# A change to a kernel

A Trainium2 kernel in Tile for eight cores. Each change is traced through the code before it is run; then its result is given, and at the end why.

## The inputs

From the reference program:

~~~python
D_MODEL = 2048
BATCH = 1
SEQ = 512
DEPTH = 1
HG_HEADS = 8
HG_DK = 128
HG_DV = 128
HG_WIDTH = HG_HEADS * HG_DK
HG_CHUNK = 64
AT_HEADS = 16
AT_KV_HEADS = 4
AT_HEAD_DIM = 64
AT_GROUP = AT_HEADS // AT_KV_HEADS
AT_WIDTH = AT_HEADS * AT_HEAD_DIM
KV_WIDTH = AT_KV_HEADS * AT_HEAD_DIM
WINDOW = 128
BLOCK = 128
N_BUCKETS = 32
MAX_EXACT = N_BUCKETS // 2
MAX_DISTANCE = 128
D_FF = 4 * D_MODEL
N_BRANCH = 2
EPS = 1e-6
NEG_INF = -1e30
IN_WIDTH = 4 * HG_WIDTH + AT_WIDTH + 2 * KV_WIDTH + N_BRANCH * D_MODEL
IN_OFFSETS = (
    HG_WIDTH,
    2 * HG_WIDTH,
    3 * HG_WIDTH,
    4 * HG_WIDTH,
    4 * HG_WIDTH + AT_WIDTH,
    4 * HG_WIDTH + AT_WIDTH + KV_WIDTH,
    4 * HG_WIDTH + AT_WIDTH + 2 * KV_WIDTH,
    4 * HG_WIDTH + AT_WIDTH + 2 * KV_WIDTH + D_MODEL,
)
kernel_name = "hgrn2_swa_sink_gated_hybrid_block"
_first_inputs = setup_float32
_narrow_inputs = setup_float32
~~~

The reference program's inputs, by name, type and shape, before any split over the cores:

~~~text
x: bfloat16 [1, 512, 2048]
c: bfloat16 [1, 2048]
w_ada: bfloat16 [1, 2048, 12288]
b_ada: bfloat16 [1, 12288]
norm1_g: bfloat16 [1, 2048]
norm2_g: bfloat16 [1, 2048]
w_in: bfloat16 [1, 2048, 9728]
hg_lb_logits: bfloat16 [2, 1024]
hg_out_norm_g: bfloat16 [1, 128]
q_norm_g: bfloat16 [1, 64]
k_norm_g: bfloat16 [1, 64]
attn_sinks: bfloat16 [1, 16]
rel_bias_table: bfloat16 [32, 16]
w_branch_hg: bfloat16 [1, 1024, 2048]
w_branch_attn: bfloat16 [1, 1024, 2048]
w_out: bfloat16 [1, 2048, 2048]
w_ff1: bfloat16 [1, 2048, 8192]
w_ff2: bfloat16 [1, 8192, 2048]
~~~

## The kernel

This version passes the check below. Parts that the changes do not touch are left out, as marked.

~~~python
import contextlib
import math
import numpy as np
import concourse.bass as bass
from concourse import mybir
A = mybir.AluOpType
F = mybir.ActivationFunctionType
X = mybir.AxisListType.X
bf = mybir.dt.bfloat16
f32 = mybir.dt.float32
u16 = mybir.dt.uint16
G = [list(range(8))]
NEG = -1e30
K = 1024
def input_shard_spec():
    return {}
def _bucket(n):
    if n < 16:
        return n
    v = np.float32(np.log(np.float32(n) / np.float32(16))) / np.float32(math.log(8.0))
    return min(16 + int(np.float32(v) * np.float32(16)), 31)
def _constants():
    onehot = np.zeros((33, 384), np.float32)
    onehot[32, :] = NEG
    for m in range(1, 129):
        onehot[_bucket(128 - m), m] = 1.0
        onehot[32, m] = 0.0
    s = np.arange(128)[:, None] % 64
    c = np.arange(64)[None, :]
    mask = (c >= s).astype(np.uint16)
    mask = np.repeat(mask[:, None, :], 4, axis=1).reshape(128, 256)
    return onehot, mask
def kernel(tc, ins, outs):
# ... lines 34 to 49 left out
    def gate(dma, other, why):
        tc.add_manual_dep(
            dma.ins,
            other.ins.name,
            mybir.DependencyInfo(mybir.DependencyClass.Sync, mybir.DependencyReason.DATA),
            reason=why,
        )
    es = contextlib.ExitStack()
    with es:
# ... lines 59 to 61 left out
        ps = es.enter_context(tc.psum_pool(name="ps", bufs=1))
        dr = es.enter_context(tc.tile_pool(name="dr", bufs=1, space=bass.MemoryType.DRAM))
        def mm_t(name):
            return ps.tile([128, 512], f32, name=name, tag="mm", bufs=2)
        def aux_t(name, shape=(128, 512), dt=f32):
            return ps.tile(list(shape), dt, name=name, tag="aux", bufs=2)
        def duo_t(name, shape, dt=f32):
            return ps.tile(list(shape), dt, name=name, tag="duo", bufs=2)
# ... lines 70 to 72 left out
        xs = big.tile([64, 2048], bf, name="xs", offset=136 * K)
        nc.sync.dma_start(out=xs[:], in_=x_d[bass.ds(pid * 64, 64), :])
        smp = cst.tile([16, 128], bf, name="smp")
        nc.scalar.dma_start(out=smp[:], in_=ins["c"][0].rearrange("(a p) -> a p", p=128))
        pid_v = nc.vector.partition_id()
        ident = cst.tile([128, 128], bf, name="ident")
        nc.scalar.dma_start(out=ident[:], in_=c_ident[:])
        tabf = cst.tile([33, 2], bf, name="tabf")
        nc.gpsimd.memset(tabf[:], 1.0)
        sinkb = cst.tile([128, 2], bf, name="sinkb")
        onehot = cst.tile([33, 384], bf, name="onehot")
        nc.scalar.dma_start(out=onehot[:], in_=c_onehot[:])
        ada1 = [big.tile([128, 2, 2, 1024], bf, name=f"ada1{h}", offset=(72 + 8 * h) * K) for h in range(2)]
        def load_ada1(h, j):
            return nc.sync.dma_start(
                out=ada1[h][:, :, j],
                in_=w_ada_d[:, bass.ds(pid * 2, 2), j * 2048 + h * 1024 : j * 2048 + h * 1024 + 1024],
            )
        for j in range(2):
            load_ada1(0, j)
        wp3 = big.tile([128, 16, 512], bf, name="wp3", offset=48 * K)
        def load_wp3(e, hh):
            ks = slice(hh * 8, hh * 8 + 8)
            return nc.sync.dma_start(
                out=wp3[:, ks, e * 256 : e * 256 + 256],
                in_=w_in_d[:, ks, bass.ds(c256 + 5632 + e * 2048, 256)],
            )
        load_wp3(0, 0)
        nc.sync.dma_start(out=tabf[0:32, :], in_=ins["rel_bias_table"][:, bass.ds(pid * 2, 2)])
        smb = cst.tile([48, 128], bf, name="smb")
        nc.sync.dma_start(out=smb[0:32, :], in_=b_ada_d[0:2].rearrange("j (a p) -> (j a) p", p=128))
        nc.sync.dma_start(out=smb[32:48, :], in_=ins["norm1_g"][0].rearrange("(a p) -> a p", p=128))
        smq = cst.tile([5, 128], bf, name="smq")
        nc.sync.dma_start(out=smq[0:2, :], in_=ins["hg_lb_logits"][:, bass.ds(c128, 128)])
        smo = cst.tile([14, 128], bf, name="smo")
        def load_gains():
            ds = [nc.scalar.dma_start(out=smq[2:3, :], in_=ins["hg_out_norm_g"][:, :])]
            for i, nm in enumerate(("q_norm_g", "k_norm_g")):
                d = nc.scalar.dma_start(
                    out=smq[3 + i : 4 + i, :].rearrange("a (o b) -> a o b", o=2),
                    in_=ins[nm][:, :].rearrange("a (o b) -> a o b", o=1).broadcast_to((1, 2, 64)),
                )
                ds.append(d)
            for d in ds:
                gate(d, sq_op, "norm first")
        def load_small():
            nc.sync.dma_start(
                out=smo[0:2, :], in_=ins["norm2_g"][0][bass.ds(c256, 256)].rearrange("(a p) -> a p", p=128)
            )
            for i in range(2):
                nc.sync.dma_start(
                    out=smo[2 + i * 6 : 8 + i * 6, :], in_=b_ada_d[:, bass.ds(c256 + i * 128, 128)]
                )
        maskt = cst.tile([128, 4, 64], u16, name="maskt")
        reset = big.tile([128, 8, 64], f32, name="reset", offset=88 * K)
        nc.gpsimd.memset(reset[:], 1.0)
        nc.gpsimd.memset(reset[:, :, 0:1], 0.0)
        mhalf = cst.tile([128, 12], f32, name="mhalf")
        nc.gpsimd.memset(mhalf[:], -0.5)
        zer = cst.tile([128, 32], bf, name="zer")
        nc.gpsimd.memset(zer[:], 0.0)
        q4 = big.tile([128, 4, 2, 128], bf, name="q4", offset=155 * K)
        nc.vector.memset(q4[:], 0.0)
        kk = big.tile([128, 4, 2, 128], bf, name="kk", offset=157 * K)
        nc.vector.memset(kk[:], 0.0)
        scT = big.tile([128, 4, 128], bf, name="scT", offset=159 * K)
        nc.vector.memset(scT[:], 0.0)
        hX = big.tile([128, 2, 8, 8, 64], bf, name="hX", offset=0)
        hT = big.tile([128, 16, 512], bf, name="hT", offset=16 * K)
        aG = [big.tile([128, 8, 16], f32, name=f"aG{h}", offset=152 * K + 512 * h) for h in range(2)]
        wp1 = big.tile([128, 16, 256], bf, name="wp1", offset=64 * K)
        kgroups = ((0, 4), (4, 8), (8, 12), (12, 16))
        def load_wp1(a, b, after):
            for co, base in ((128, 1024), (0, 0)):
                d = nc.sync.dma_start(out=wp1[:, a:b, co : co + 128], in_=w_in_d[:, a:b, bass.ds(c128 + base, 128)])
                gate(d, after, "weights after the gathers")
        with tc.collective(
            replica_groups=G, shared_outs=[hX[:], aG[0][:], aG[1][:]], sems=4, stream="a"
        ) as cc:
            ssq1 = cst.tile([64, 2], f32, name="ssq1")
            rst1 = cst.tile([64, 1], f32, name="rst1")
            sq = big.tile([64, 2048], bf, name="sq", offset=140 * K)
            csig = cst.tile([16, 128], f32, name="csig")
            cact = cst.tile([16, 128], bf, name="cact")
# ... lines 157 to 164 left out
            pcb = ps.tile([128, 64], bf, name="pcb", tag="mm", bufs=2)
            nc.tensor.transpose(pcb[:, 0:16], cact[:], ident[0:16, 0:16])
            cT = cst.tile([128, 18], bf, name="cT")
# ... lines 168 to 173 left out
            ms = tmp.tile([64, 1], f32, name="ms", tag="ms")
            nc.vector.tensor_scalar(ms[:], ssq1[:, 0:1], ssq1[:, 1:2], 1e-6, A.add, A.add)
            gate(nc.gpsimd.tensor_tensor(rst1[:], ms[:], mhalf[0:64, 0:1], A.pow), cact_op, "modulation first")
            xn = big.tile([64, 2048], bf, name="xn", offset=144 * K)
            xT = big.tile([128, 2, 8, 64], bf, name="xT", offset=148 * K)
# ... lines 179 to 191 left out
            def send_a(h, dst):
                aS = cst.tile([128, 16], f32, name=f"aS{h}")
                cp = nc.vector.tensor_copy(aS[:], dst[:, 0:16])
                n = cc.remote_dma_broadcast_einops(
                    aG[h][:], aS[:], remote_sem=cc.sems[2 + h], repeat="R p e -> S p R e"
                )
                cc.wait_inc(cc.sems[2 + h], n, acquire=[aG[h][:]])
                return cp
            def send_x(q):
                n = cc.remote_dma_broadcast_einops(
                    hX[:, q], xT[:, q], remote_sem=cc.sems[q], repeat="R p k f -> S p R k f"
                )
                trig = cc.last_trigger
                cc.wait_inc(cc.sems[q], n, acquire=[hX[:, q]])
                return trig
            def norm_x(q):
                xo_ = nc.vector.tensor_scalar(
                    xn[:, q * 1024 : q * 1024 + 1024], xs[:, q * 1024 : q * 1024 + 1024], rst1[:], None, A.mult
                )
                pt = aux_t("pt", (128, 8, 64), bf)
                for i in range(8):
                    o = (q * 8 + i) * 128
                    last = nc.tensor.transpose(pt[:, i], xn[:, o : o + 128], ident[0:64, 0:64])
                cp = nc.scalar.copy(xT[:, q], pt[:])
                return xo_, last, cp
            pada = mm_t("pada")
            last_g = gemv_rows(pada, 0, 0)[1]
            warm = aux_t("warm")
            def keep_warm(count, after):
                for i in range(count):
                    op = nc.tensor.matmul(
                        warm[:], ident[:], kk[:, 0:2].rearrange("p a b c -> p (a b c)"), start=True, stop=True
                    )
                    gate(op, after, "keeps the clock up until the gathers land")
            last_pt = norm_x(0)[1]
            gate(gemv_rows(pada, 0, 1)[0], last_pt, "token transposes first")
# ... lines 228 to 230 left out
            psm = ps.tile([128, 64], bf, name="psm", tag="mm", bufs=2)
            gate(nc.tensor.transpose(psm[:, 0:48], smb[:], ident[0:48, 0:48]), last_pt, "token transposes first")
            smT = cst.tile([128, 48], f32, name="smT")
            nc.vector.tensor_copy(smT[:], psm[:, 0:48])
            def b_col(j, i):
                n = 2 + i * 6 + j
                return smO[:, n : n + 1]
# ... lines 238 to 250 left out
            rbx = big.tile([128, 2, 6, 128], bf, name="rbx", offset=166 * K)
            nc.gpsimd.memset(rbx[:, :, 0], NEG)
            eds = []
            for hh in range(2):
                tb = tmp.tile([33, 128], bf, name="tb", tag="wk2", bufs=4)
# ... lines 256 to 260 left out
                et = tmp.tile([128, 384], bf, name="et", tag="wk", bufs=3)
                nc.scalar.copy(et[:], pe[:, 0:384])
                ed = dr.tile([128, 384], bf, name=f"ed{hh}")
                eds.append((ed, et))
            keep_warm(6, last_pe)
            for j in range(2):
                gate(load_ada1(1, j), cpA, "after the first gather")
            for a, b in kgroups[:2]:
                load_wp1(a, b, cpA)
            mod = cst.tile([128, 2, 2, 8], f32, name="mod")
            def modulation(h):
                red = tmp.tile([128, 16], f32, name="red", tag="red")
                nc.vector.tensor_reduce(red[:], aG[h][:].rearrange("p r e -> p e r"), X, A.add)
                bv = smT[:, 0:32].rearrange("p (j m) -> p j m", j=2)[:, :, h * 8 : h * 8 + 8]
                nc.vector.tensor_tensor(mod[:, h], red[:].rearrange("p (j m) -> p j m", j=2), bv, A.add)
                nc.vector.scalar_tensor_tensor(
                    mod[:, h, 1], mod[:, h, 1], 1.0, smT[:, 32 + h * 8 : 40 + h * 8], A.add, A.mult
                )
            def modulate(h):
                for k in range(8):
                    op = nc.vector.tensor_scalar(
                        hT[:, h * 8 + k].rearrange("p (r f) -> p r f", r=8),
                        hX[:, h, :, k],
                        mod[:, h, 1, k : k + 1],
                        mod[:, h, 0, k : k + 1],
                        A.mult,
                        A.add,
                    )
                return op
# ... lines 290 to 302 left out
            cpB = send_a(1, padb)
            gate(send_x(1), cpB, "first half and its weights go ahead")
            modulation(1)
            last_h = modulate(1)
        for a, b in ((8, 10), (10, 12), (12, 16)):
            load_wp1(a, b, cpB)
        wp2 = big.tile([128, 16, 448], bf, name="wp2", offset=32 * K)
        kvo = pid * 256 - (pid // 2) * 448 + 5120
        wada = {}
        def load_ada(nm, j, off):
            w = big.tile([128, 16, 256], bf, name="wada_" + nm, offset=off * K)
            d = nc.sync.dma_start(out=w[:], in_=w_ada_d[:, :, bass.ds(c256 + j * 2048, 256)])
            wada[nm] = w
            return d
        for a, b in ((0, 2), (2, 4)) + kgroups[1:]:
            if a == 8:
                mk = nc.sync.dma_start(out=maskt[:], in_=c_mask[:].rearrange("p (a b) -> p a b", a=4))
                gate(mk, cpB, "weights first")
                d = nc.sync.dma_start(
                    out=sinkb[:], in_=ins["attn_sinks"][0:1, bass.ds(pid * 2, 2)].broadcast_to((128, 2))
                )
                gate(d, cpB, "weights first")
                for ed, et in eds:
                    gate(nc.sync.dma_start(out=ed[:], in_=et[:]), cpB, "weights first")
            for co, wd, base in (
                (0, 128, c128 + 2048),
                (128, 128, c128 + 3072),
                (256, 128, c128 + 4096),
                (384, 64, kvo),
            ):
                nc.sync.dma_start(out=wp2[:, a:b, co : co + wd], in_=w_in_d[:, a:b, bass.ds(base, wd)])
        for hh in range(2):
            band = eds[hh][0][:].rearrange("p f -> (p f)")[0 : 128 * 383].rearrange("(p f) -> p f", f=383)
            nc.sync.dma_start(out=rbx[:, hh, 2:4].rearrange("p a b -> p (a b)"), in_=band[:, 0:256])
        load_wp3(0, 1)
        load_wp3(1, 0)
        wbr = big.tile([128, 2, 8, 256], bf, name="wbr", offset=88 * K)
        wout = big.tile([128, 16, 256], bf, name="wout", offset=96 * K)
        xo = cst.tile([128, 4, 256], bf, name="xo")
        def load_late(after):
            gate(load_ada("sc2", 4, 144), after, "weights after the gathers")
            load_small()
            nc.sync.dma_start(out=wbr[:, 0], in_=w_bh_d[:, :, bass.ds(c256, 256)])
            nc.sync.dma_start(out=wbr[:, 1], in_=w_ba_d[:, :, bass.ds(c256, 256)])
            nc.sync.dma_start(out=wout[:], in_=w_out_d[:, :, bass.ds(c256, 256)])
            nc.sync.dma_start(
                out=xo[:], in_=x_d.rearrange("(t p) d -> p t d", p=128)[:, :, bass.ds(c256, 256)]
            )
            load_ada("sh2", 3, 136)
        kvG = [big.tile([128, 8, 2, 64], bf, name=f"kvG{b}", offset=(136 + 2 * b) * K) for b in range(2)]
        kvS = cst.tile([128, 2, 2, 64], bf, name="kvS")
        kvsel = cst.tile([128, 2, 2, 2, 64], bf, name="kvsel")
        kv_slot = (pid_v // 2) * 2
        oS = cst.tile([128, 2, 2, 256], bf, name="oS")
        oG = [big.tile([128, 2, 8, 256], bf, name=f"oG{b}", offset=(72 + 8 * b) * K) for b in range(2)]
        th = cst.tile([128, 2, 2, 512], bf, name="th")
        cco = tc.collective(replica_groups=G, shared_outs=[o[:] for o in oG + kvG], sems=6, stream="o")
        with cco as cc:
            pf = aux_t("pf")
            pq = aux_t("pq")
            for k in range(16):
                op = nc.tensor.matmul(pf[:], wp1[:, k, 128:256], hT[:, k], start=(k == 0), stop=(k == 15))
                if k == 0:
                    gate(op, last_g0, "gate projections first")
                if k == 12:
                    psm2 = duo_t("psm2", (128, 16), bf)
                    gate(nc.tensor.transpose(psm2[:, 0:5], smq[:], ident[0:5, 0:5]), op, "projections first")
                    smU = cst.tile([128, 5], f32, name="smU")
                    gate(nc.vector.tensor_copy(smU[:], psm2[:, 0:5]), last_h, "modulation first")
                last_p1 = nc.tensor.matmul(pq[:], wp1[:, k, 0:128], hT[:, k], start=(k == 0), stop=(k == 15))
            lbd = cst.tile([128, 2], f32, name="lbd")
            lb = cst.tile([128, 2], f32, name="lb")
            nc.vector.tensor_tensor(lbd[:, 0:1], smU[:, 0:1], smU[:, 1:2], A.subtract)
            nc.scalar.activation(lb[:, 0:1], lbd[:, 0:1], F.Sigmoid)
            nc.scalar.activation(lb[:, 1:2], lbd[:, 0:1], F.Sigmoid, scale=-1.0)
            fl = lambda z: z[:].rearrange("p a b -> p (a b)")
            ft = big.tile([128, 512], f32, name="ft", offset=104 * K)
            nc.scalar.activation(ft[:], pf[:], F.Sigmoid)
            qs = big.tile([128, 512], f32, name="qs", offset=106 * K)
            nc.scalar.activation(qs[:], pq[:], F.Sigmoid)
            nc.vector.tensor_scalar(ft[:], ft[:], lb[:, 1:2], lb[:, 0:1], A.mult, A.add)
            lf = big.tile([128, 512], f32, name="lf", offset=108 * K)
            nc.scalar.activation(lf[:], ft[:], F.Ln)
            nc.vector.tensor_tensor(qs[:], qs[:], pq[:], A.mult)
            kt = big.tile([128, 512], f32, name="kt", offset=110 * K)
            nc.vector.tensor_scalar(kt[:], ft[:], -1.0, 1.0, A.mult, A.add)
            bt = big.tile([128, 8, 64], f32, name="bt", offset=112 * K)
            nc.vector.tensor_tensor_scan(fl(bt), fl(reset), lf[:], 0.0, A.mult, A.add)
            dt_ = big.tile([128, 8, 64], f32, name="dt_", offset=114 * K)
            nc.vector.tensor_tensor(dt_[:], bt[:], bt[:, :, 31:32].broadcast_to((128, 8, 64)), A.subtract)
            dl = big.tile([128, 8, 64], f32, name="dl", offset=116 * K)
            nc.vector.tensor_tensor(dl[:], bt[:, :, 63:64].broadcast_to((128, 8, 64)), bt[:], A.subtract)
            e1 = big.tile([128, 512], f32, name="e1", offset=118 * K)
            e2 = big.tile([128, 512], f32, name="e2", offset=120 * K)
# ... lines 397 to 400 left out
            q1 = big.tile([128, 512], bf, name="q1", offset=152 * K)
            k1 = big.tile([128, 512], bf, name="k1", offset=153 * K)
            k3 = big.tile([128, 512], bf, name="k3", offset=154 * K)
# ... lines 404 to 432 left out
            onesf = cst.tile([128, 128], f32, name="onesf")
            nc.gpsimd.memset(onesf[:], 1.0)
            cTf = cst.tile([128, 16], f32, name="cTf")
            gate(nc.scalar.copy(cTf[:], cT[:, 0:16]), cp_x, "token norms first")
            def dve_gemv(w, steps):
                acc = tmp.tile([128, 256], f32, name="acc", tag="acc", bufs=2)
                for k in range(16):
                    if k == 0:
                        op = nc.vector.tensor_scalar(acc[:], w[:, 0], cTf[:, 0:1], None, A.mult)
                    else:
                        op = nc.vector.scalar_tensor_tensor(
                            acc[:], w[:, k], cTf[:, k : k + 1], acc[:], A.mult, A.add
                        )
                    if k in steps:
                        steps[k](op)
                return acc
            p2 = [duo_t("p2", (128, 2, 512)) for _ in range(2)]
            def p2_mm(k, t):
                op = nc.tensor.matmul(
                    p2[t // 2][:, t % 2, 0:448],
                    hT[:, k, t * 128 : (t + 1) * 128],
                    wp2[:, k],
                    start=(k == 0),
                    stop=(k == 15),
                )
                if k == 0:
                    gate(op, last_p1, "first projections first")
                return op
            vh = big.tile([128, 4, 128], bf, name="vh", offset=160 * K)
            sg = big.tile([128, 4, 128], f32, name="sg", offset=161 * K)
            qk = big.tile([128, 4, 4, 64], bf, name="qk", offset=164 * K)
            ssqk = cst.tile([128, 4, 3], f32, name="ssqk")
            rqk = cst.tile([128, 4, 3], f32, name="rqk")
            sqk = big.tile([128, 4, 3, 64], f32, name="sqk", offset=118 * K)
            Sf = big.tile([128, 8, 128], f32, name="Sf", offset=130 * K)
            Sb = big.tile([128, 8, 128], bf, name="Sb", offset=134 * K)
            sinkf = cst.tile([128, 2], f32, name="sinkf")
            gate(nc.gpsimd.tensor_copy(sinkf[:], sinkb[:]), last_q4, "scores first")
            gqk = cst.tile([128, 1], f32, name="gqk")
            nc.vector.tensor_scalar(gqk[:], smU[:, 3:4], smU[:, 4:5], 0.125, A.mult, A.mult)
            ghalf = cst.tile([128, 1], f32, name="ghalf")
            nc.vector.tensor_scalar(ghalf[:], smU[:, 2:3], 0.5, None, A.mult)
            qT = big.tile([128, 2, 512], bf, name="qT", offset=169 * K)
            nmx = cst.tile([128, 2, 4], f32, name="nmx")
            mx = cst.tile([128, 2, 4], f32, name="mx")
            sums = cst.tile([128, 2, 4], f32, name="sums")
            esk = cst.tile([128, 2, 4], f32, name="esk")
            rden = cst.tile([128, 2, 4], f32, name="rden")
            pp = big.tile([128, 2, 2, 2, 256], bf, name="pp", offset=122 * K)
            pT = big.tile([128, 2, 2, 4, 128], bf, name="pT", offset=126 * K)
            sso = cst.tile([128, 4], f32, name="sso")
            ro = cst.tile([128, 4], f32, name="ro")
            on = big.tile([128, 4, 128], bf, name="on", offset=152 * K)
            ob = big.tile([128, 4, 2, 64], bf, name="ob", offset=153 * K)
            lgs, pOs, pts = {}, {}, {}
            last_on = {}
            def ch(eng, op):
                if eng in last_on:
                    tc.add_manual_dep(
                        op.ins,
                        last_on[eng].ins.name,
                        mybir.DependencyInfo(mybir.DependencyClass.NoSync, mybir.DependencyReason.DATA),
                        reason="order on this engine",
                    )
                last_on[eng] = op
                return op
            V, S, P, T = (lambda op: ch("v", op)), (lambda op: ch("s", op)), (lambda op: ch("p", op)), (lambda op: ch("t", op))
            rq = lambda b: rqk[:, 2 * b : 2 * b + 2].rearrange("p t (a b) -> p t a b", b=1)
            mh = lambda a: mhalf[:, 0 : 2 * a].rearrange("p (a b) -> p a b", a=2)
            def send(dst, src, sem, pat):
                n = cc.remote_dma_broadcast_einops(dst, src, remote_sem=cc.sems[sem], repeat=pat)
                P(cc.last_trigger)
                cc.wait_inc(cc.sems[sem], n, acquire=[dst])
            def kv_send(b):
                op = S(nc.scalar.copy(kvS[:, b], p2[b][:, :, 384:448]))
                send(kvG[b][:], kvS[:, b], 4 + b, "R p t d -> S p R t d")
                return op
            def from_psum(b):
                p, ts = p2[b], slice(2 * b, 2 * b + 2)
                S(nc.scalar.activation(sqk[:, ts, 0:2], p[:, :, 256:384].rearrange("p t (a b) -> p t a b", a=2), F.Square))
                S(nc.scalar.copy(vh[:, ts], p[:, :, 0:128]))
                tg = tmp.tile([128, 2, 128], f32, name="tg", tag="wk", bufs=3)
                S(nc.scalar.activation(tg[:], p[:, :, 128:256], F.Tanh, scale=0.5))
                return tg
            def ssq(b, lo, hi):
                ts = slice(2 * b, 2 * b + 2)
                V(nc.vector.tensor_reduce(ssqk[:, ts, lo:hi], sqk[:, ts, lo:hi], X, A.add))
                V(nc.vector.tensor_scalar(ssqk[:, ts, lo:hi], ssqk[:, ts, lo:hi], 1.0 / 64, 1e-6, A.mult, A.add))
            def rms(b, lo, hi):
                ts = slice(2 * b, 2 * b + 2)
                P(nc.gpsimd.tensor_tensor(rqk[:, ts, lo:hi], ssqk[:, ts, lo:hi], mh(hi - lo), A.pow))
            def q_scale(b):
                ts = slice(2 * b, 2 * b + 2)
                qp = p2[b][:, :, 256:384].rearrange("p t (a b) -> p t a b", a=2)
                V(nc.vector.tensor_tensor(qk[:, ts, 0:2], qp, rq(b)[:, :, 0:2].broadcast_to((128, 2, 2, 64)), A.mult))
            def gate_scale(b, tg):
                ts = slice(2 * b, 2 * b + 2)
                V(nc.vector.scalar_tensor_tensor(sg[:, ts], tg[:], 1.0, p2[b][:, :, 128:256], A.add, A.mult))
            def kv_pick(b):
                V(nc.vector.tensor_copy(kvsel[:, b], kvG[b][:, bass.ds(kv_slot, 2)]))
                kq = kvsel[:, b, 0].rearrange("p t (a b) -> p t a b", a=1)
                S(nc.scalar.activation(sqk[:, 2 * b : 2 * b + 2, 2:3], kq, F.Square))
            def k_scale(b):
                ts = slice(2 * b, 2 * b + 2)
                kq = kvsel[:, b, 0].rearrange("p t (a b) -> p t a b", a=1)
                V(
                    nc.vector.tensor_tensor(
                        qk[:, ts, 2:4],
                        kq.broadcast_to((128, 2, 2, 64)),
                        rq(b)[:, :, 2:3].broadcast_to((128, 2, 2, 64)),
                        A.mult,
                    )
                )
            pus, pqTs, ptps = {}, {}, {}
            def updates(b):
                pu = pus[b] = aux_t("pu", (128, 4, 128))
                for n in range(4 * b, min(4 * b + 4, 7)):
                    T(nc.tensor.matmul(pu[:, n % 4], kk[:, n // 2, n % 2], vh[:, n // 2], start=True, stop=True))
            def states(b):
                pu, ns = pus[b], range(4 * b, min(4 * b + 4, 7))
                for n in ns:
                    if n == 0:
                        V(nc.vector.tensor_copy(Sf[:, 0], pu[:, 0]))
                    else:
                        V(
                            nc.vector.scalar_tensor_tensor(
                                Sf[:, n], Sf[:, n - 1], bt[:, n, 63:64], pu[:, n % 4], A.mult, A.add
                            )
                        )
            def states_bf(b):
                m = slice(4 * b, min(4 * b + 4, 7))
                S(nc.scalar.copy(Sb[:, m], Sf[:, m]))
            def qk_T(b):
                pqT = pqTs[b] = aux_t("pqT", (128, 2, 256), bf)
                for i in range(2):
                    for t in range(2):
                        T(
                            nc.tensor.transpose(
                                pqT[:, i, t * 128 : (t + 1) * 128],
                                qk[:, 2 * b + t, 2 * i : 2 * i + 2].rearrange("p a b -> p (a b)"),
                                ident[:],
                            )
                        )
            def qk_evac(b):
                hf = slice(256 * b, 256 * b + 256)
                V(nc.vector.tensor_scalar(qT[:, 0, hf], pqTs[b][:, 0], gqk[:], None, A.mult))
                S(nc.scalar.copy(qT[:, 1, hf], pqTs[b][:, 1]))
            def logits(b):
                lg = lgs[b] = duo_t("lg", (128, 2, 2, 256))
                for h in range(2):
                    T(
                        nc.tensor.matmul(
                            lg[:, h].rearrange("p n s -> p (n s)"),
                            ident[:],
                            rbx[:, h, 2 * b : 2 * b + 4].rearrange("p a b -> p (a b)"),
                            start=True,
                            stop=False,
                        )
                    )
                for h in range(2):
                    hs = slice(h * 64, h * 64 + 64)
                    for i in range(2):
                        n = 2 * b + i
                        lo = 0 if n else 128
                        T(
                            nc.tensor.matmul(
                                lg[:, h, i, lo:256],
                                qT[hs, 0, n * 128 : (n + 1) * 128],
                                qT[hs, 1, n * 128 - 128 + lo : (n + 1) * 128],
                                start=False,
                                stop=(i == 1),
                            )
                        )
            def hg_mm(b):
                pO = pOs[b] = aux_t("pO", (128, 2, 128))
                for i in range(2):
                    t = 2 * b + i
                    T(nc.tensor.matmul(pO[:, i], scT[:, t], vh[:, t], start=True, stop=False))
                    for c in range(2):
                        n = 2 * t + c
                        if n == 0:
                            continue
                        T(nc.tensor.matmul(pO[:, i], q4[:, t, c], Sb[:, n - 1], start=False, stop=(c == 1)))
            def maxima(b):
                ns = slice(2 * b, 2 * b + 2)
                V(nc.vector.tensor_reduce(mx[:, :, ns], lgs[b][:], X, A.max))
                for h in range(2):
                    V(nc.vector.tensor_scalar(nmx[:, h, ns], mx[:, h, ns], sinkf[:, h : h + 1], -1.0, A.max, A.mult))
            def exps(b, h):
                for i in range(2):
                    n = 2 * b + i
                    lo = 0 if n else 128
                    S(
                        nc.scalar.activation(
                            pp[:, b, h, i, lo:256],
                            lgs[b][:, h, i, lo:256],
                            F.Exp,
                            bias=nmx[:, h, n : n + 1],
                            accum_out=sums[:, h, n : n + 1],
                        )
                    )
            def sink_exps(b):
                ns = slice(2 * b, 2 * b + 2)
                for h in range(2):
                    S(nc.scalar.activation(esk[:, h, ns], nmx[:, h, ns], F.Exp, bias=sinkf[:, h : h + 1]))
            osgs = {}
            def hg_square(b):
                so = tmp.tile([128, 2, 128], f32, name="so", tag="wk", bufs=3)
                S(nc.scalar.activation(so[:], pOs[b][:], F.Square))
                return so
            def hg_ssq(b, so):
                ts = slice(2 * b, 2 * b + 2)
                V(nc.vector.tensor_reduce(sso[:, ts], so[:], X, A.add))
                V(nc.vector.tensor_scalar(sso[:, ts], sso[:, ts], 1.0 / 128, 1e-6, A.mult, A.add))
                P(nc.gpsimd.tensor_tensor(ro[:, ts], sso[:, ts], mhalf[:, 0:2], A.pow))
            def hg_gate(b):
                osg = osgs[b] = tmp.tile([128, 2, 128], f32, name="osg", tag="wk", bufs=3)
                V(nc.vector.tensor_tensor(osg[:], pOs[b][:], sg[:, 2 * b : 2 * b + 2], A.mult))
            def hg_norm(b):
                ts = slice(2 * b, 2 * b + 2)
                V(
                    nc.vector.tensor_tensor(
                        on[:, ts],
                        osgs[b][:],
                        ro[:, ts].rearrange("p (a b) -> p a b", b=1).broadcast_to((128, 2, 128)),
                        A.mult,
                    )
                )
            def hg_T(b):
                pot = aux_t("pot", (128, 2, 128), bf)
                for i in range(2):
                    T(nc.tensor.transpose(pot[:, i], on[:, 2 * b + i], ident[:]))
                S(nc.scalar.activation(oS[:, b, 0], pot[:].rearrange("p a b -> p (a b)"), F.Copy, scale=ghalf[:]))
            def weights_T(b):
                ptp = ptps[b] = aux_t("ptp", (128, 2, 4, 128), bf)
                f = 0 if b else 1
                for h in range(2):
                    for i in range(2):
                        for x in range(f if i == 0 else 0, 2):
                            T(
                                nc.tensor.transpose(
                                    ptp[:, h, 2 * i + x], pp[:, b, h, i, x * 128 : (x + 1) * 128], ident[:]
                                )
                            )
            def weights_evac(b):
                f, ns = (0 if b else 1), slice(2 * b, 2 * b + 2)
                V(nc.vector.tensor_copy(pT[:, b, :, f:4], ptps[b][:, :, f:4]))
                V(nc.vector.tensor_tensor(rden[:, :, ns], sums[:, :, ns], esk[:, :, ns], A.add))
                V(nc.vector.reciprocal(rden[:, :, ns], rden[:, :, ns]))
            def attn_mm(b):
                ns = slice(2 * b, 2 * b + 2)
                po = aux_t("po", (128, 2, 2, 64))
                for h in range(2):
                    for i in range(2):
                        n = 2 * b + i
                        xs_ = range(0 if n else 1, 2)
                        for x in xs_:
                            T(
                                nc.tensor.matmul(
                                    po[:, i, h],
                                    pT[:, b, h, 2 * i + x],
                                    kvsel[:, (n - 1 + x) // 2, 1, (n - 1 + x) % 2],
                                    start=(x == xs_[0]),
                                    stop=(x == 1),
                                )
                            )
                V(
                    nc.vector.tensor_tensor(
                        ob[:, ns],
                        po[:],
                        rden[:, :, ns].rearrange("p h (n o) -> p n h o", o=1).broadcast_to((128, 2, 2, 64)),
                        A.mult,
                    )
                )
            def attn_T(b):
                poT = aux_t("poT", (128, 2, 128), bf)
                for i in range(2):
                    T(nc.tensor.transpose(poT[:, i], ob[:, 2 * b + i].rearrange("p a b -> p (a b)"), ident[:]))
                return S(nc.scalar.copy(oS[:, b, 1], poT[:].rearrange("p a b -> p (a b)")))
            def send_o(b, e):
                send(oG[b][:, e], oS[:, b, e], 2 * b + e, "R p f -> S p R f")
# ... lines 714 to 730 left out
            steps = gate_steps()
            def fill(n):
                for _ in range(n):
                    next(steps, None)
            for k in range(8):
                for t in range(4):
                    p2_mm(k, t)
            for k in range(8, 16):
                for t in range(2):
                    T(p2_mm(k, t))
            kv_op = kv_send(0)
            gate(load_wp3(1, 1), kv_op, "weights after the gathers")
            gate(load_ada("g1", 2, 0), kv_op, "weights after the gathers")
            tg0 = from_psum(0)
            ssq(0, 0, 2)
            rms(0, 0, 2)
            second = [(k, t) for k in range(8, 16) for t in (2, 3)]
            for k, t in second[:5]:
                T(p2_mm(k, t))
            updates(0)
            for k, t in second[5:]:
                T(p2_mm(k, t))
            states(0)
            kv_pick(0)
            states_bf(0)
            q_scale(0)
            gate_scale(0, tg0)
            ssq(0, 2, 3)
            load_late(kv_send(1))
            rms(0, 2, 3)
            tg1 = from_psum(1)
            ssq(1, 0, 2)
            rms(1, 0, 2)
            k_scale(0)
            fill(5)
            qk_T(0)
            updates(1)
            qk_evac(0)
            kv_pick(1)
            states(1)
            states_bf(1)
            fill(3)
            logits(0)
            hg_mm(0)
            ssq(1, 2, 3)
            rms(1, 2, 3)
            q_scale(1)
            so0 = hg_square(0)
            maxima(0)
            exps(0, 0)
            k_scale(1)
            hg_ssq(0, so0)
            fill(6)
            qk_T(1)
            qk_evac(1)
            exps(0, 1)
            hg_gate(0)
            gate_scale(1, tg1)
            fill(3)
            logits(1)
            weights_T(0)
            hg_mm(1)
            sink_exps(0)
            hg_norm(0)
            so1 = hg_square(1)
            maxima(1)
            hg_gate(1)
            hg_ssq(1, so1)
            weights_evac(0)
            fill(2)
            hg_T(0)
            exps(1, 0)
            exps(1, 1)
            fill(4)
            attn_mm(0)
            fill(2)
            attn_T(0)
            send_o(0, 0)
            send_o(0, 1)
            hg_norm(1)
            fill(1)
            hg_T(1)
            send_o(1, 0)
            sink_exps(1)
            fill(4)
            weights_T(1)
            weights_evac(1)
            fill(4)
            attn_mm(1)
            fill(3)
            last_o = attn_T(1)
            send_o(1, 1)
            fill(48)
        brow = cst.tile([1, 256], bf, name="brow")
        nc.sync.dma_start(out=brow[:], in_=b_ada_d[5:6, bass.ds(c256, 256)])
        ones1 = cst.tile([1, 128], bf, name="ones1")
        nc.gpsimd.memset(ones1[:], 1.0)
        onesb = cst.tile([128, 128], bf, name="onesb")
        nc.gpsimd.memset(onesb[:], 1.0)
        gb = cst.tile([128, 2, 256], f32, name="gb")
        ss2 = cst.tile([128, 2, 2], f32, name="ss2")
        def gate_bcast(acc, after):
            pgb = aux_t("pgb")
            hi = tmp.tile([128, 256], bf, name="hi", tag="wk2", bufs=4)
            lo = tmp.tile([128, 256], bf, name="lo", tag="wk2", bufs=4)
            nc.vector.tensor_copy(hi[:], acc[:])
            nc.vector.tensor_tensor(lo[:], acc[:], hi[:], A.subtract)
            op = nc.tensor.matmul(pgb[:, 0:256], ones1[:], brow[:], start=True, stop=False)
            gate(op, after, "after the projections")
            nc.tensor.matmul(pgb[:, 0:256], onesb[:], hi[:], start=False, stop=False)
            nc.tensor.matmul(pgb[:, 0:256], onesb[:], lo[:], start=False, stop=True)
            nc.vector.tensor_copy(gb[:, 1], pgb[:, 0:256])
        wf1 = [big.tile([128, 16, 256], bf, name=f"wf1{q}", offset=o * K) for q, o in enumerate((32, 40, 64, 104))]
        def load_wf1(piece, after):
            q, h = piece // 2, piece % 2
            ks = slice(h * 8, h * 8 + 8)
            d = nc.sync.dma_start(out=wf1[q][:, ks], in_=w_f1_d[:, ks, bass.ds(pid * 1024 + q * 256, 256)])
            gate(d, after, "weights between the gathers")
        for piece in range(3):
            load_wf1(piece, last_o)
        wf2 = [big.tile([128, 32, 256], bf, name=f"wf2{q}", offset=(48, 136)[q] * K) for q in range(2)]
        def load_wf2(piece, after):
            a = (piece % 4) * 8
            d = nc.sync.dma_start(
                out=wf2[piece // 4][:, a : a + 8], in_=w_f2_d[:, piece * 8 : piece * 8 + 8, bass.ds(c256, 256)]
            )
            gate(d, after, "weights between the gathers")
        mG = [big.tile([128, 8, 2, 128], bf, name=f"mG{c}", offset=(16 + 4 * c) * K) for c in range(4)]
        sG = [cst.tile([128, 8, 1], f32, name=f"sG{c}") for c in range(4)]
        h2G = [big.tile([128, 8, 2, 128], bf, name=f"h2G{c}", offset=4 * c * K) for c in range(4)]
        x1 = cst.tile([128, 4, 256], f32, name="x1")
        ss1 = cst.tile([128, 4], f32, name="ss1")
        rs2 = cst.tile([128, 4], f32, name="rs2")
        ccm = tc.collective(
            replica_groups=G, shared_outs=[m[:] for m in mG + sG + h2G], sems=12, stream="m"
        )
        with ccm as cc:
            um = big.tile([128, 2, 512], f32, name="um", offset=116 * K)
            def branch(dst, e, b, ts):
                for j in range(2):
                    for k in range(8):
                        op = nc.tensor.matmul(
                            dst[:, j],
                            wbr[:, e, k, j * 128 : j * 128 + 128],
                            oG[b][:, e, k, ts],
                            start=(k == 0),
                            stop=(k == 7),
                        )
                return op
            def merge(c, pb):
                ts = slice(c * 128, (c + 1) * 128)
                ua = tmp.tile([128, 2, 128], f32, name="ua", tag="ua", bufs=2)
                nc.vector.scalar_tensor_tensor(ua[:], th[:, 1, :, ts], 1.0, pb, A.add, A.mult)
                mS = tmp.tile([128, 2, 128], bf, name="mS", tag="wk2", bufs=4)
                op = nc.vector.tensor_tensor(mS[:], um[:, :, ts], ua[:], A.add)
                n = cc.remote_dma_broadcast_einops(
                    mG[c][:], mS[:], remote_sem=cc.sems[c], repeat="R p j t -> S p R j t"
                )
                cc.wait_inc(cc.sems[c], n, acquire=[mG[c][:]])
                for piece in ((), (3,), (), ())[c]:
                    load_wf1(piece, op)
            for b in range(2):
                ts = slice(b * 256, b * 256 + 256)
                pbh = aux_t("pbh", (128, 2, 256))
                branch(pbh, 0, b, slice(0, 256))
                nc.vector.scalar_tensor_tensor(um[:, :, ts], th[:, 0, :, ts], 1.0, pbh[:], A.add, A.mult)
                for i in range(2):
                    pb = mm_t("pb")[:, 0:256].rearrange("p (j t) -> p j t", j=2)
                    last_br = branch(pb, 1, b, slice(i * 128, i * 128 + 128))
                    merge(2 * b + i, pb)
                if b == 0:
                    psm3 = duo_t("psm3", (128, 16), bf)
                    nc.tensor.transpose(psm3[:, 0:14], smo[:], ident[0:14, 0:14])
                    smO = cst.tile([128, 14], f32, name="smO")
                    nc.vector.tensor_copy(smO[:], psm3[:, 0:14])
                    psc2 = duo_t("psc2", (128, 64))
                    gate(gemv(psc2[:, 0:2], wada["sc2"], 0)[0], last_br, "branches first")
                    for i in range(2):
                        nc.vector.tensor_scalar(ss2[:, i, 0:1], psc2[:, i : i + 1], b_col(4, i), 1.0, A.add, A.add)
                        nc.vector.tensor_scalar(ss2[:, i, 0:1], ss2[:, i, 0:1], smO[:, i : i + 1], None, A.mult)
                    pg1 = duo_t("pg1", (128, 64))
                    gemv(pg1[:, 0:2], wada["g1"], 0)
                    gc = cst.tile([128, 2], f32, name="gc")
                    dg = tmp.tile([128, 2, 128], f32, name="dg", tag="acc", bufs=2)
            for i in range(2):
                nc.vector.tensor_scalar(gc[:, i : i + 1], pg1[:, i : i + 1], b_col(2, i), 0.5, A.add, A.mult)
                nc.vector.tensor_scalar(dg[:, i], ident[:], gc[:, i : i + 1], None, A.mult)
            pgb1 = duo_t("pgb1", (128, 256))
            for i in range(2):
                op = nc.tensor.matmul(pgb1[:, i * 128 : i * 128 + 128], onesf[:], dg[:, i], start=True, stop=True)
                gate(op, last_br, "branches first")
# ... lines 922 to 937 left out
            def out_x1(c, pw, after_dve=None, after_add=None):
# ... lines 939 to 944 left out
                sx = tmp.tile([128, 256], f32, name="sx", tag="wk", bufs=3)
                op = nc.scalar.activation(sx[:], x1[:, c], F.Square, accum_out=ss1[:, c : c + 1])
                for piece in ((4,), (), (), ())[c]:
                    load_wf1(piece, op)
                n = cc.remote_dma_broadcast_einops(
                    sG[c][:], ss1[:, c : c + 1], remote_sem=cc.sems[4 + c], repeat="R p f -> S p R f"
                )
                cc.wait_inc(cc.sems[4 + c], n, acquire=[sG[c][:]])
            def norm2_a(c, after=None):
                sm = tmp.tile([128, 1], f32, name="sm", tag="sm")
                op = nc.vector.tensor_reduce(sm[:], sG[c][:].rearrange("p r f -> p (r f)"), X, A.add)
                if after is not None:
                    gate(op, after, "norm of an earlier chunk first")
                first = nc.vector.tensor_scalar(sm[:], sm[:], 1.0 / 2048, 1e-6, A.mult, A.add)
                nc.gpsimd.tensor_tensor(rs2[:, c : c + 1], sm[:], mhalf[:, 0:1], A.pow)
                x1n = tmp.tile([128, 256], bf, name="x1n", tag="wk2", bufs=4)
                xn_op = nc.vector.tensor_scalar(x1n[:], x1[:, c], rs2[:, c : c + 1], None, A.mult)
                return first, xn_op, x1n
            def norm2_b(c, x1n, after=None):
                pxt = aux_t("pxt", (128, 2, 128), bf)
                h2S = tmp.tile([128, 2, 128], bf, name="h2S", tag="wk2", bufs=4)
                for i in range(2):
                    op = last_tr = nc.tensor.transpose(pxt[:, i], x1n[:, i * 128 : (i + 1) * 128], ident[:])
                    if i == 0 and after is not None:
                        gate(op, after, "projections first")
                for i in range(2):
                    last = nc.vector.tensor_scalar(
# ... lines 972 to 982 left out
            psh = duo_t("psh", (128, 64))
            gate(gemv(psh[:, 0:2], wada["sh2"], 0)[0], pw1, "projections first")
            for i in range(2):
                op = nc.vector.tensor_scalar(ss2[:, i, 1:2], psh[:, i : i + 1], b_col(3, i), None, A.add)
# ... lines 987 to 998 left out
            n3 = norm2_b(3, a3[2])
        for piece in range(4):
            load_wf2(piece, (n2, n3)[piece // 2][1])
        ffS = big.tile([128, 4, 8, 128], bf, name="ffS", offset=128 * K)
        ffG = [big.tile([128, 8, 8, 128], bf, name=f"ffG{c}", offset=o * K) for c, o in enumerate((72, 88, 112, 16))]
        yG = [big.tile([128, 8, 256], bf, name=f"yG{c}", offset=(152 + 4 * c) * K) for c in range(4)]
        with tc.collective(
            replica_groups=G, shared_outs=[y[:] for y in ffG + yG], sems=13, stream="f"
        ) as cc:
            for c in range(4):
                for g in range(2):
                    pf1 = mm_t("pf1").rearrange("p (m t) -> p m t", m=4)
                    for i in range(4):
                        m = g * 4 + i
                        for k in range(16):
# ... lines 1014 to 1020 left out
                            if k == 0 and (c == 0 and m >= 4 or c == 1):
                                gate(op, (n2 if c == 0 and m < 7 else n3)[0], "norms of the last chunks first")
                    rl = tmp.tile([128, 4, 128], f32, name="rl", tag="wk", bufs=3)
                    nc.scalar.activation(rl[:], pf1[:], F.Relu)
                    ld = nc.vector.tensor_tensor(ffS[:, c, g * 4 : g * 4 + 4], rl[:], rl[:], A.mult)
                    if c == 0:
                        gate(ld, a3[1], "norms of the last chunks first")
                    n = cc.remote_dma_broadcast_einops(
                        ffG[c][:, :, g * 4 : g * 4 + 4],
# ... lines 1030 to 1038 left out
            wg2 = big.tile([128, 16, 256], bf, name="wg2", offset=0)
            d = nc.sync.dma_start(out=wg2[:], in_=w_ada_d[:, :, bass.ds(c256 + 5 * 2048, 256)])
            gate(d, ff_c1, "weights between the gathers")
            def ff2(c):
                pf2 = mm_t("pf2") if c < 2 else aux_t("pf2")
                for r in range(8):
                    for m in range(8):
                        k = r * 8 + m
                        op = nc.tensor.matmul(
                            pf2[:, 0:256], ffG[c][:, r, m], wf2[k // 32][:, k % 32], start=(k == 0), stop=(k == 63)
                        )
                return pf2, op
            def finish(c, pf2):
                yt = tmp.tile([128, 256], f32, name="yt", tag="wk", bufs=3)
                nc.vector.tensor_tensor(yt[:], pf2[:, 0:256], gb[:, 1], A.mult)
                yo = tmp.tile([128, 256], bf, name="yo", tag="wk2", bufs=4)
                nc.vector.tensor_tensor(yo[:], yt[:], x1[:, c], A.add)
                n = cc.remote_dma_broadcast_einops(
                    yG[c][:], yo[:], remote_sem=cc.sems[8 + c], repeat="R p f -> S p R f"
                )
                cc.wait_inc(cc.sems[8 + c], n, acquire=[yG[c][:]])
                nc.sync.dma_start(
                    out=out_d[c * 128 : (c + 1) * 128, :], in_=yG[c][:].rearrange("p r f -> p (r f)")
                )
# ... lines 1063 to 1068 left out
            for h in range(2):
# ... lines 1070 to 1079 left out
                yt = tmp.tile([128, 128], f32, name="yt3", tag="wk", bufs=3)
                nc.vector.tensor_tensor(yt[:], pf3[:, 0:128], gb[:, 1, hs], A.mult)
                yo = tmp.tile([128, 128], bf, name="yo3", tag="wk2", bufs=4)
# ... lines 1083 to 1090 left out
~~~

## The check

Each version is built for the chip and then run in the instruction-level simulator with its race detector on. The run must end, and the outputs must be finite and agree with the reference within bounds. A version can fail by a data race, a semaphore race, a deadlock, NaN or inf, wrong values, a read of memory that it has not written, or a refusal by the build. The simulator fills memory that was never written with NaN and refuses most reads of bytes that still belong to an earlier tile. Tile gives a tile its slot at its first write; tiles of one tag take their slots in the order in which the code first writes them, while other ready work may be reordered; a deadlock over slots is found when the kernel is built. The race detector takes semaphore waits and drains, with what follows from them, as order. Queue order serves between TensorE's matmuls and transposes, except in the row-tile case below; on another engine it does not order a compute instruction's write after an earlier compute instruction's read, whatever the distance. It also counts as data races, when nothing orders them, two engines on one PSUM bank and 32-partition quadrant, reads included; two matmuls from different row tiles of one tiling mode into one bank and quadrant; and two Pool instructions in which different Q7 cores both read or both write the same 16 partitions, the cores being counted from each operand's start partition. A wait on an engine's compute instruction covers its earlier compute instructions. Most reads of SBUF or PSUM bytes last written under another tensor's name are refused, padding included.

## Change 1, to the kernel above

~~~diff
--- before.py
+++ after.py
@@ -348,7 +348,6 @@
             nc.sync.dma_start(
                 out=xo[:], in_=x_d.rearrange("(t p) d -> p t d", p=128)[:, :, bass.ds(c256, 256)]
             )
-            load_ada("sh2", 3, 136)
         kvG = [big.tile([128, 8, 2, 64], bf, name=f"kvG{b}", offset=(136 + 2 * b) * K) for b in range(2)]
         kvS = cst.tile([128, 2, 2, 64], bf, name="kvS")
         kvsel = cst.tile([128, 2, 2, 2, 64], bf, name="kvsel")
@@ -762,60 +761,60 @@
             ssq(1, 0, 2)
             rms(1, 0, 2)
             k_scale(0)
-            fill(5)
+            fill(6)
             qk_T(0)
             updates(1)
             qk_evac(0)
+            gate_scale(1, tg1)
+            q_scale(1)
             kv_pick(1)
-            states(1)
-            states_bf(1)
             fill(3)
             logits(0)
             hg_mm(0)
             ssq(1, 2, 3)
             rms(1, 2, 3)
-            q_scale(1)
             so0 = hg_square(0)
             maxima(0)
-            exps(0, 0)
             k_scale(1)
             hg_ssq(0, so0)
-            fill(6)
+            exps(0, 0)
+            fill(8)
             qk_T(1)
             qk_evac(1)
             exps(0, 1)
+            states(1)
+            states_bf(1)
             hg_gate(0)
-            gate_scale(1, tg1)
-            fill(3)
+            hg_norm(0)
+            fill(2)
             logits(1)
+            sink_exps(0)
+            fill(1)
             weights_T(0)
             hg_mm(1)
-            sink_exps(0)
-            hg_norm(0)
             so1 = hg_square(1)
             maxima(1)
+            weights_evac(0)
             hg_gate(1)
             hg_ssq(1, so1)
-            weights_evac(0)
+            exps(1, 0)
+            fill(5)
+            hg_T(0)
+            exps(1, 1)
             fill(2)
-            hg_T(0)
-            exps(1, 0)
-            exps(1, 1)
-            fill(4)
             attn_mm(0)
-            fill(2)
+            fill(3)
             attn_T(0)
             send_o(0, 0)
             send_o(0, 1)
+            sink_exps(1)
+            weights_T(1)
             hg_norm(1)
-            fill(1)
+            weights_evac(1)
+            fill(2)
             hg_T(1)
             send_o(1, 0)
-            sink_exps(1)
-            fill(4)
-            weights_T(1)
-            weights_evac(1)
-            fill(4)
+            fill(1)
             attn_mm(1)
             fill(3)
             last_o = attn_T(1)
@@ -846,8 +845,9 @@
             ks = slice(h * 8, h * 8 + 8)
             d = nc.sync.dma_start(out=wf1[q][:, ks], in_=w_f1_d[:, ks, bass.ds(pid * 1024 + q * 256, 256)])
             gate(d, after, "weights between the gathers")
-        for piece in range(3):
+        for piece in range(2):
             load_wf1(piece, last_o)
+        gate(load_ada("sh2", 3, 136), last_o, "weights after the gathers")
         wf2 = [big.tile([128, 32, 256], bf, name=f"wf2{q}", offset=(48, 136)[q] * K) for q in range(2)]
         def load_wf2(piece, after):
             a = (piece % 4) * 8
@@ -887,7 +887,7 @@
                     mG[c][:], mS[:], remote_sem=cc.sems[c], repeat="R p j t -> S p R j t"
                 )
                 cc.wait_inc(cc.sems[c], n, acquire=[mG[c][:]])
-                for piece in ((), (3,), (), ())[c]:
+                for piece in ((), (2,), (), (3,))[c]:
                     load_wf1(piece, op)
             for b in range(2):
                 ts = slice(b * 256, b * 256 + 256)
~~~

### Trace

1. The diff, in order.
 - `load_late` loses `load_ada("sh2", 3, 136)`: `big` bytes 136K to 144K.
 - Scheduling list: fill counts change. `gate_scale(1, tg1)` and `q_scale(1)` come earlier. `states(1)` and `states_bf(1)` go after `exps(0, 1)`. `exps(0, 0)`, `hg_norm(0)`, `sink_exps`, `weights_evac`, `weights_T(1)` and others shift. Touched: tag "aux" (2 slots), tag "duo" (2), tag "wk" (3), and the v/s/p/t chains.
 - `load_wf1` runs for pieces 0 and 1 after `last_o`; then the sh2 load, gated on `last_o`.
 - `merge` now loads piece 2 at c=1 and piece 3 at c=3.

2. sh2 load. The tile is 16*256*2 = 8192 bytes per partition, 136K to 144K. `kvG` holds 136K to 140K, last read by `kv_pick(1)`, which precedes `last_o` by data: `attn_mm(1)` reads `kvsel[:, 1]`. Its reader, `gemv(psh[:, 0:2], wada["sh2"], 0)`, still comes later in the code, and `wada["sh2"]` is set before it. `wf2[1]` (136K to 152K) is first written later still. This closes, with one writer before the one visible reader.

3. wf1 pieces. Piece 2 is q=1, h=0 (k 0 to 7 at 40K); piece 3 is q=1, h=1 (k 8 to 15). Pieces 0 and 1 fill `wf1[0]`, and piece 4 stays in `out_x1`. Each piece is still issued once, before the printed `pf1` loop. No missing write appears.

4. Tag "wk", 3 slots, in order: et0, et1, tg0, tg1, so0, osg0, so1, osg1. tg1 takes et0's slot, so0 takes et1's, osg0 takes tg0's after `gate_scale(0, tg0)`, so1 takes tg1's after `gate_scale(1, tg1)`, now early, and osg1 takes so0's after `hg_ssq(0, so0)`. Every release stands before its claim in the code, so this tag keeps moving.

5. Tag "duo": p2[0], p2[1], then lg0, lg1. lg0 needs p2[0] free: its readers `kv_send(0)`, `from_psum(0)`, `q_scale(0)`, `gate_scale(0)` all stand before `logits(0)`. lg1 needs p2[1] free: its readers `q_scale(1)` and `gate_scale(1)` now stand even earlier. `q_scale(1)` reads `rqk[:, 2:4, 0:2]`, written by `rms(1, 0, 2)`, already traced above. Fine.

6. Tag "aux", 2 slots, new order in this stretch: pu0, pqT0, pu1, pO0, pqT1, ptp0, pO1. Does each claim find a slot?
 - pu0 and pqT0 occupy both.
 - pu1 (`updates(1)`) needs pu0 free: `states(0)` is early on V. It gets that slot.
 - pO0 (`hg_mm(0)`) needs pqT0 free: `qk_evac(0)` reads it on V and S, and stands before. It gets that slot.
 - pqT1 (`qk_T(1)`) now needs pu1 or pO0 free.

7. Who frees pu1? Only `states(1)` reads it: `V(nc.vector.scalar_tensor_tensor(Sf[:, n], Sf[:, n - 1], ..., pu[:, n % 4], ...))` for n = 4, 5, 6. In the old list it stood right after `kv_pick(1)`, before `logits(0)`, so pu1 was free well before `qk_T(1)`. In the new list it stands after `qk_evac(1)` and `exps(0, 1)`.

8. Who frees pO0? `hg_square(0)` on S and `hg_gate(0)` on V: `V(nc.vector.tensor_tensor(osg[:], pOs[b][:], ...))`. `hg_gate(0)` stands after `states(1)`.

9. Could V run `states(1)` or `hg_gate(0)` ahead of `qk_evac(1)`? `ch` gives each V op an edge from the previous one: `tc.add_manual_dep(op.ins, last_on[eng].ins.name, ... NoSync ...)`. The first op of `states(1)` depends on the V op before it, the `tensor_scalar` of `qk_evac(1)`, since `exps(0, 1)` is all S. That op reads `pqTs[1][:, 0]`, which `qk_T(1)` writes. Reordering is therefore barred.

10. Could `qk_T(1)` claim a slot before pO0? The T chain puts `hg_mm(0)` before `qk_T(1)`, and tiles of one tag are first written in code order. Even if it could, pO0 would only swap places in the queue, but it cannot.

11. The cycle: `qk_T(1)` waits for an aux slot; the slots' releases wait for `states(1)` (pu1) and `hg_gate(0)` (pO0); both wait on the V chain behind `qk_evac(1)`; `qk_evac(1)` waits for `qk_T(1)`. `fill(8)` comes before it; `gate_steps` is partly left out, but any aux use there could only add demand and cannot release pu1 or pO0.

12. The remaining moves: `weights_T(1)` before `hg_T(1)` reads `pp[:, 1]` written by the earlier `exps(1, ...)`; `weights_evac(1)` reads `esk` after `sink_exps(1)`. `states_bf(1)` precedes `hg_mm(1)`, which reads `Sb`. No data is missing there.

13. The slot cycle holds on every schedule and is met while the kernel is scheduled at build, before any race or value could matter. Forecast: a deadlock over the two "aux" slots at `qk_T(1)`.

Verdict before the run: it deadlocks (chance of passing: 3 in 100).

### Result

The version deadlocked.

~~~text
concourse.bass_interp.DeadlockException: Deadlock detected!
Tile pqT_727 (needed by I-728, InstMatmult from kernel.py::569) is waiting for a slot of tag 'aux' of pool 'ps' (bufs=2); all of that tag's slots are held by pO_697, pu_676.
If the tiles on a line above must be live at the same time, raise bufs= for their tag or give some of them another tag.
Core 0, ins I-729, InstMatmult from kernel.py::569 deadlocked waiting for instruction I-728, InstMatmult from kernel.py::569 to start in instruction I-729
Core 0, ins I-730, InstMatmult from kernel.py::569 deadlocked waiting for instruction I-728, InstMatmult from kernel.py::569 to start in instruction I-730
Core 0, ins I-732, InstTensorScalarPtr from kernel.py::577 deadlocked waiting for instruction I-731, InstMatmult from kernel.py::569 to complete in instruction I-732
Core 0, ins I-732, InstTensorScalarPtr from kernel.py::577 deadlocked waiting for instruction I-728, InstMatmult from kernel.py::569 to complete in instruction I-732
Core 0, ins I-732, InstTensorScalarPtr from kernel.py::577 deadlocked waiting for instruction I-730, InstMatmult from /opt
~~~

## Trying a fix

Step 11 found this fault: I-728 is the first transpose of `qk_T(1)`, `pO_697` and `pu_676` hold both `aux` slots, and I-732 is `qk_evac(1)`. One holder's last reader must precede `qk_T(1)`; moving only `states(1)` frees `pu`.

~~~diff
--- before.py
+++ after.py
@@ -779,9 +779,9 @@
             hg_ssq(0, so0)
             exps(0, 0)
+            states(1)
             fill(8)
             qk_T(1)
             qk_evac(1)
             exps(0, 1)
-            states(1)
             states_bf(1)
             hg_gate(0)
~~~

`states(1)` needs only `updates(1)` and `states(0)`, both emitted earlier, so the `pu` slot frees before `qk_T(1)` claims it. Every later printed `aux` claim then finds a holder whose readers all stand before it, and `states_bf(1)` still precedes `hg_mm(1)`. No space is added. The remaining risks are the left-out `gate_steps` and a second fault in the moved loads that the deadlock hid; both look small. Chance of passing: 88 in 100.

The patched version passed the check.

The run confirms that freeing `pu` before `qk_T(1)` removes the deadlock, and no second fault shows; the patched version was not run on a chip. The patch cures the fault for the check. It gives up `states(1)` behind `exps(0, 1)`, while `states_bf(1)` stays there. By the printed code, moving `hg_gate(0)` ahead of `qk_T(1)` would free `pO` instead, since `hg_square(0)` already stands there; that version was not run. For "needs only `updates(1)` and `states(0)`": `states(1)` also reads `bt[:, n, 63:64]`, written earlier.

## Why change 1 failed

A tile of a full tag can start only after all readers of some holder are done, so at least one holder must have no reader that depends on the new tile. This follows from `bufs=2`, the check's statement on slots and the edges that `ch` adds. Before the change `states(1)` stood ahead of `logits(0)`, which released `pu` without needing the later `pqT`.

On a chip. The build stops while the instructions are being ordered, so no program exists and nothing reaches a chip.

The trace in hindsight. The forecast was right, and by the true cause; steps 7, 8, 9 and 11 decided it and hold. One remark is inexact: step 11 calls `gate_steps` partly left out, while only its call is printed and its definition is left out. The forecast rests nothing on it, since extra slot use could not release `pu` or `pO`. The pass of the patched version shows that the remaining moves in steps 2 to 5 and 12, the sh2 load and the shifted wf1 pieces among them, meet no objection from the check.

To carry over. When a change moves the reader of a slot-limited tile later in a chained engine order, check whether the next claim on that tag now feeds an instruction ahead of that reader on the same chain, and whether every other holder of the tag is held back by that claim too.
